# A change to a kernel

A Trainium2 kernel in Tile. Each change is traced through the code before it is run; then its result is given, and at the end why.

## The inputs

From the reference program:

~~~python
D_MODEL = 1024
BATCH = 1
SEQ = 512
DEPTH = 1
HEAD_DIM = 64
MIX_WIDTH = D_MODEL
N_HEADS_A = (MIX_WIDTH // 2) // HEAD_DIM
N_HEADS_B = (MIX_WIDTH // 2) // HEAD_DIM
D_NOPE = HEAD_DIM
D_ROPE = HEAD_DIM // 2
KV_RANK = 2 * HEAD_DIM
V_DIM = HEAD_DIM
IDX_HEADS = 8
IDX_DIM = HEAD_DIM
TOPK_MAX = 256
Q_BLOCK = 128
DILATED_PATTERNS = ((128, 1), (512, 4), (2048, 16))
CROSS_HEADS = 4
CROSS_HEAD_DIM = D_MODEL // CROSS_HEADS
MEM_TOKENS = 256
D_FF = 4 * D_MODEL
ROPE_THETA = 10000.0
NORM_EPS = 1e-6
IN_SIZES = (N_HEADS_A * D_NOPE,
            N_HEADS_A * D_ROPE,
            KV_RANK,
            D_ROPE,
            IDX_HEADS * IDX_DIM,
            IDX_DIM,
            IDX_HEADS,
            3 * N_HEADS_B * HEAD_DIM)
IN_COLS = 512 + 256 + 128 + 32 + 512 + 64 + 8 + 1536 if D_MODEL == 1024 else int(np.sum(IN_SIZES))
DEPTH_2 = 2
GRID_W = 64
CTX_LEN = 256
MIX_WIDTH_2 = D_MODEL
S5_WIDTH = (3 * MIX_WIDTH_2) // 4
S5_H = 16
S5_P = 64
CONV_K = 3
def setup_inputs(seed=0):
    out = dict(first_inputs(seed))
    for name, value in second_inputs(seed + 1).items():
        if name != "x":
            out[name + "_2"] = value
    return out
def setup_inputs(seed=0):
    import zlib
    import numpy as np
    out = dict(_drawn_inputs(seed))
    spreads = {}
    factors = {'norm_mix_g': 3.369,
     'kv_norm_g': 8.0,
     'norm_cross_g': 8.0,
     'norm_mem_g': 8.0,
     'norm_mlp_g': 3.66,
     'norm_final_g': 3.396,
     'ctx_2': 64.0,
     'c_ctx_2': 64.0,
     'norm_g_2': 8.0,
     'ada_b_2': 3.788,
     's5_lam_re_2': 64.0,
     's5_lam_im_2': 38.976,
     's5_log_step_2': 55.712,
     's5_b_re_2': 48.64,
     's5_b_im_2': 45.264,
     's5_c_re_2': 51.76,
     's5_c_im_2': 54.728,
     's5_d_2': 7.582,
     's5_glu_w_2': 2.945,
     's5_glu_b_2': 42.579,
     'pool_scale_2': 40.98,
     'final_g_2': 7.983}
    for name, (base, spread) in spreads.items():
        noise = np.random.default_rng([zlib.crc32(name.encode()), seed]).standard_normal(out[name].shape)
        drawn = base * np.exp(spread * noise) if base else spread * noise
        out[name] = __import__('jax').numpy.asarray(drawn.astype(out[name].dtype))
    for name, factor in factors.items():
        out[name] = (out[name] * factor).astype(out[name].dtype)
    return out
~~~

## The kernel

This version passes the check below. Parts that the changes do not touch are left out, as marked.

~~~python
import math
from itertools import chain
import numpy as np
import concourse.bass as bass
import concourse.tile as tile
from concourse import bacc, mybir
from concourse._compat import with_exitstack
from concourse.bass_utils import run_bass_kernel_spmd
from concourse.masks import make_identity
F32 = mybir.dt.float32
F32R = mybir.dt.float32r
AF = mybir.ActivationFunctionType
OP = mybir.AluOpType
AX = mybir.AxisListType
PSUM = bass.MemoryType.PSUM
S = 512
D = 1024
NB = S // 128
NEG = -1e30
TAKEN = -3e38
def shape_constants():
    f = np.float32
    c = {}
    def rope_tables(d):
        inv = np.power(f(10000.0), -np.arange(0, d, 2, dtype=f) / f(d)).astype(f)
        ang = (np.arange(S, dtype=f)[:, None] * inv[None, :]).astype(f)
        cos, sin = np.cos(ang), np.sin(ang)
        return np.concatenate([cos, cos], 1), np.concatenate([-sin, sin], 1)
# ... lines 29 to 67 left out
class Net:
    def __init__(self, ctx, tc, A, dbg=None):
        self.ctx, self.tc, self.nc, self.A = ctx, tc, tc.nc, A
        self._dbg = dbg or {}
        self.n = 0
    def dbg(self, name, ap):
        if name in self._dbg:
            self.nc.gpsimd.dma_start(self._dbg[name], ap)
    def nm(self, s):
        self.n += 1
        return f"{s}_{self.n}"
    def setup(self):
        ctx, tc, nc, A = self.ctx, self.tc, self.nc, self.A
        P = lambda name, bufs, **k: ctx.enter_context(tc.tile_pool(name=name, bufs=bufs, **k))
        self.const = P("const", 1)
        self.sm = P("sm", 8)
        self.wp = P("wp", 2)
        self.t4 = P("t4", 12)
        self.big = P("big", 9)
        self.ps = P("ps", 1, space=PSUM)
        self.dram = P("dram", 1, space=bass.MemoryType.DRAM)
        self.ident = self.const.tile([128, 128], F32, name="ident")
        make_identity(nc, self.ident)
        self.mhalf = self.const.tile([128, 1], F32, name="mhalf")
        nc.vector.memset(self.mhalf, -0.5)
        self.sides = []
        self.late = []
    def t4k(self, name):
        return self.t4.tile([128, D], F32, tag="t4", name=self.nm(name))
    def b8(self, name, shape, dtype=F32, pool=None):
        return (pool or self.big).tile(list(shape), dtype, tag="b8", name=self.nm(name))
    def wload(self, src, nk, cols, pool=False, tile=None):
        nc = self.nc
        if not isinstance(cols[0], tuple):
            cols = [cols]
        n = sum(b - a for a, b in cols)
        raw = self.wp.tile([128, nk, n], F32, tag="raw", name=self.nm("raw"))
        o = 0
        for a, b in cols:
            nc.sync.dma_start(raw[:, :, o:o + b - a], src[:, a:b].rearrange("(k p) n -> p k n", p=128))
            o += b - a
        tile = tile or (lambda what, *a: self.wp.tile(*a, tag=what, name=self.nm(what)))
        hi = tile("whi", [128, nk, n], F32R)
        nc.scalar.activation(hi, raw, AF.Copy)
        lo = tile("wlo", [128, nk, n], F32R)
        for k in range(0, nk, 2) if pool else ():
            nc.gpsimd.tensor_sub(lo[:, k:k + 2], raw[:, k:k + 2], hi[:, k:k + 2].bitcast(F32))
        if not pool:
            nc.vector.tensor_sub(lo, raw, hi.bitcast(F32))
        return hi, lo
    def bank(self, tag, bufs):
        return self.ps.tile([128, 512], F32, tag=tag, bufs=bufs, name=self.nm(tag))
    def mm(self):
        return self.bank("mm", 3)
    def trp(self):
        return self.bank("tr", 2)
    def behind(self, n=200):
        return self.tc.high_priority(offset=-n)
    def step(self):
        for side in self.sides:
            next(side, None)
    def after(self, n, f):
        self.late.append((n, f))
    def flush(self, all=False):
        late, self.late = self.late, []
        for n, f in late:
            if n == 1 or all:
                f()
            else:
                self.late.append((n - 1, f))
    def mm3(self, out, ks):
        nc = self.nc
        n = len(ks)
        for i, ((lh, ll), (rh, rl)) in enumerate(ks):
            nc.tensor.matmul(out, lh, rh, start=(i == 0), stop=False)
            nc.tensor.matmul(out, lh, rl, start=False, stop=False)
            nc.tensor.matmul(out, ll, rh, start=False, stop=(i == n - 1))
    def gemm_tok(self, hT, W, cols, evac, blocks=range(NB), pool=99, last=1, then=None, ready=()):
        nk = len(hT)
        nums = list(range(len(cols)))
        groups = [[n] for n in nums[:len(cols) - last]] + [nums[len(cols) - last:]]
        for g in groups:
            ws = [ready[n] if n < len(ready) else self.wload(W, nk, cols[n], n >= pool) for n in g]
            self.step()
            for i in blocks:
                for n, w in zip(g, ws):
                    c = cols[n]
                    self.tok(hT, w, i, c[0] if not isinstance(c[0], tuple) else c[0][0], evac)
                if then and g is groups[-1]:
                    then(i)
        if then:
            self.flush(True)
    def tok(self, hT, w, i, c, evac):
        wh, wl = w
        n = wh.shape[2]
        p = self.mm()[:, :n]
        t = slice(i * 128, i * 128 + 128)
        self.mm3(p, [((h[:, t], l[:, t]), (wh[:, k], wl[:, k])) for k, (h, l) in enumerate(hT)])
        self.flush()
        evac(i, c, n, p)
    def gemm_ch(self, hT, W, cols, evac, pool=99, first=0, ready=()):
        nk = len(hT)
        nt = hT[0][0].shape[1]
        nums = list(range(len(cols)))
        groups = ([(nums[:first], 2)] if first else []) + [([n], 1) for n in nums[first:]]
        for g, parts in groups:
            ws = [ready[n] if n < len(ready) else self.wload(W, nk, cols[n], n >= pool) for n in g]
            self.step()
            for q in range(parts):
                t = slice(q * nt // parts, (q + 1) * nt // parts)
                for n, (wh, wl) in zip(g, ws):
                    for m in range(wh.shape[2] // 128):
                        p = self.mm()[:, :nt // parts]
                        u = slice(m * 128, m * 128 + 128)
                        self.mm3(p, [((wh[:, k, u], wl[:, k, u]), (h[:, t], l[:, t])) for k, (h, l) in enumerate(hT)])
                        self.flush()
                        evac(cols[n][0] + m * 128, t, p)
    def row(self, ap, dst):
        self.nc.gpsimd.dma_start(dst, bass.AP(tensor=ap.tensor, offset=ap.offset, ap=[[0, 128], [1, dst.shape[1]]]))
        return dst
    def rms(self, x, n, junk, eps=1e-6):
        nc = self.nc
        ss = self.sm.tile([128, 1], F32, tag="ss", name=self.nm("ss"))
        nc.scalar.activation(junk, x, AF.Square, scale=1.0 / math.sqrt(n), accum_out=ss)
        r = self.sm.tile([128, 1], F32, tag="rinv", name=self.nm("rinv"))
        nc.gpsimd.tensor_scalar(r, ss, eps, 1.0, op0=OP.add, op1=OP.mult)
        nc.gpsimd.tensor_tensor(r, r, self.mhalf, op=OP.pow)
        return r
    def new_T(self, what, nk=8, nt=S, pool=None):
        per = 2048 // nt
        g = [(self.b8(what + "h", (128, per, nt), F32R, pool), self.b8(what + "l", (128, per, nt), F32R, pool))
             for _ in range(nk // per)]
        return g, [(h[:, k], l[:, k]) for h, l in g for k in range(per)]
    def to_T(self, h, parts, i, perm=False):
        nc = self.nc
        t = slice(i * 128, i * 128 + 128)
        per = parts[0][0].shape[1]
        nk = per * len(parts)
        for k0 in range(0, nk, 4):
            p = self.trp().rearrange("p (k t) -> p k t", t=128)
            for k in range(4):
                nc.tensor.transpose(p[:, k], h[:, (k0 + k) * 128:(k0 + k + 1) * 128], self.ident)
            hi, lo = parts[k0 // per]
            k = k0 % per
            if perm:
                f = lambda a: a[:, k:k + 4].rearrange("p a (k c) -> p a c k", k=8)[:, :, i * 16:i * 16 + 16]
                self.split(p.rearrange("p a (c k) -> p a c k", k=8), f(hi), f(lo))
            else:
                self.split(p, hi[:, k:k + 4, t], lo[:, k:k + 4, t])
    def split(self, src, hi, lo):
        self.nc.scalar.activation(hi, src, AF.Copy)
        self.nc.vector.tensor_sub(lo, src, hi.bitcast(F32))
    def norm_T(self, x, g, hT, i, shift=None, perm=False, wait=0):
        nc = self.nc
        h = self.t4k("h")
        r = self.rms(x, D, h)
        nc.vector.scalar_tensor_tensor(h, x, r, g, op0=OP.mult, op1=OP.mult)
        if shift is not None:
            nc.vector.tensor_add(h, h, shift)
        self.after(wait + 1, lambda: self.to_T(h, hT, i, perm))
        if not wait:
            self.flush()
    def gain_row(self, ap):
        return self.row(ap, self.t4k("gain"))
    def rope(self, src, dst, cos, sin, nh, d):
        nc = self.nc
        hd = d // 2
        n = nh * d
        t = self.t4k("rope")
        a = t[:, :n].rearrange("p (h d) -> p h d", d=d)
        b = t[:, 512:512 + n].rearrange("p (h d) -> p h d", d=d)
        nc.vector.tensor_mul(a, src, cos[:, None, :].to_broadcast([128, nh, d]))
        nc.vector.tensor_mul(b[:, :, :hd], src[:, :, hd:], sin[:, None, :hd].to_broadcast([128, nh, hd]))
        nc.vector.tensor_mul(b[:, :, hd:], src[:, :, :hd], sin[:, None, hd:].to_broadcast([128, nh, hd]))
        nc.vector.tensor_add(dst, a, b)
    def load_x(self):
        nc, A = self.nc, self.A
        x = []
        for i in range(NB):
            t = self.t4k("x")
            nc.sync.dma_start(t, A["x"][0, i * 128:(i + 1) * 128, :])
            x.append(t)
        return x
    def tr(self, srcs, dst, vec=False):
        nc = self.nc
        p = self.trp().rearrange("p (k t) -> p k t", t=128)[:, :len(srcs)]
        m = srcs[0].shape[1]
        for k, s in enumerate(srcs):
            nc.tensor.transpose(p[:m, k], s, self.ident)
        if vec:
            nc.vector.tensor_copy(dst, p[:m])
        else:
            nc.scalar.activation(dst, p[:m], AF.Copy)
    def proj(self):
        nc, A = self.nc, self.A
        W = A["w_in"][0]
        R3 = lambda p, d: p.rearrange("p (h d) -> p h d", d=d)
        ts = [slice(i * 128, i * 128 + 128) for i in range(NB)]
        g = self.gain_row(A["norm_mix_g"][0])
        hp, hT = self.new_T("hT")
        for i, x in enumerate(self.load_x()):
            self.norm_T(x, g, hp, i)
        tab = self.t4k("tab")
        rt = tab[:, :NB * 192].rearrange("p (i n) -> p i n", i=NB)
        nc.gpsimd.dma_start(rt, A["k_rope"].rearrange("(i p) n -> p i n", p=128))
        masks = self.t4k("masks")
        nc.gpsimd.dma_start(masks, A["k_masks"])
        self.dmask, self.cmask = masks[:, :512], masks[:, 512:]
        kvg = self.row(A["kv_norm_g"][0], tab[:, 768:896])
        c64 = [rt[:, i, 0:64] for i in range(NB)]
        s64 = [rt[:, i, 64:128] for i in range(NB)]
        c32 = [rt[:, i, 128:160] for i in range(NB)]
        s32 = [rt[:, i, 160:192] for i in range(NB)]
        kc = self.t4k("kc")
        ckvT, self.kiT = kc[:, :512], kc[:, 512:]
        self.kaT = [self.b8("kaT", (128, 4, 512)) for _ in range(2)]
        self.qaT = [self.b8("qaT", (128, 4, 512)) for _ in range(2)]
        self.kbT = self.b8("kbT", (128, 4, 512), pool=self.big2)
        self.qbT = self.b8("qbT", (128, 4, 512), pool=self.big2)
        self.va = self.b8("va", (128, NB, 512), pool=self.big2)
        self.vb = self.b8("vb", (128, NB, 512), pool=self.big2)
        self.madd = [self.cmask[:, 384:]] + [None] * 3
        iq = [None] + [self.t4k(f"iq{i}") for i in range(1, NB)]
        qiT = [None] + [R3(t[:, :512], 128) for t in iq[1:]]
        self.wi = [None] + [self.sm.tile([128, 8], F32, name=f"wi{i}", bufs=1) for i in range(1, NB)]
# ... lines 293 to 299 left out
        def sbuf(p, n):
            t = self.t4k("pe")
            nc.scalar.activation(t[:, :n], p, AF.Copy)
            return t[:, :n]
        def e_lat(i, c, n, p):
            p = sbuf(p, n)
            t = self.t4k("lat")
# ... lines 307 to 313 left out
            if i:
                nc.gpsimd.tensor_scalar(self.wi[i], p[:, 224:232], 8 ** -0.5 * 64 ** -0.5, 0.0, op0=OP.mult, op1=OP.add)
            def late():
                pp = self.trp()
                nc.tensor.transpose(pp[:, :128], ckv, self.ident)
                nc.tensor.transpose(pp[:32, 128:256], kr, self.ident)
                nc.tensor.transpose(pp[:, 256:384], t[:, 256:384], self.ident)
                nc.scalar.activation(kc.rearrange("p (a t) -> p a t", a=2)[:, :, ts[i]],
                                     pp.rearrange("p (a t) -> p a t", a=2)[:, :, :128], AF.Copy)
                for k in self.kaT:
                    nc.vector.tensor_copy(k[64:96, :, ts[i]], pp[:32, None, 128:256].to_broadcast([32, 4, 128]))
            self.after(1, late)
        def e_idx(i, c, n, p):
            if i == 0:
                return
            p = sbuf(p, n)
            t = self.t4k("qi")[:, :n]
            self.rope(R3(p, 64), R3(t, 64), c64[i], s64[i], 4, 64)
            h = (c - 928) // 128
            self.after(1, lambda: self.tr([t[:, :128], t[:, 128:]], qiT[i][:, h:h + 2]))
        self.gemm_tok(hT, W, [((768, 928), (1440, 1512))], e_lat)
        self.gemm_tok(hT, W, cols(928, 1440, 256), e_idx, blocks=range(1, NB))
        def e_b(dst, base):
            def f(i, c, n, p):
                h0 = (c - base) // 64
                t = self.t4k("qkb")[:, :256]
                self.rope(R3(sbuf(p, n), 64), R3(t, 64), c64[i], s64[i], 4, 64)
                self.step()
                self.after(1, lambda: self.tr([t[:, :128], t[:, 128:]], dst[:, h0 // 2:h0 // 2 + 2, ts[i]], vec=bool(i % 2)))
            return f
        def e_v(i, c, n, p):
            c -= 2536
            nc.scalar.activation(self.vb[:, i, c:c + n], p, AF.Copy)
            self.step()
        self.sides = [chain(*[self.index(i, qiT[i], iq[i][:, 512:]) for i in range(1, NB)])]
        self.gemm_tok(hT, W, cols(2024, 2536, 256), e_b(self.kbT, 2024), pool=0)
        self.gemm_tok(hT, W, cols(1512, 2024, 256), e_b(self.qbT, 1512), pool=0)
        self.gemm_tok(hT, W, cols(2536, 3048, 256), e_v, pool=0)
        self.ob = self.new_T("ob", nk=4)
        for i in range(NB):
            self.attend(i, 0)
        for _ in self.sides[0]:
            pass
        for a in range(4):
            p = self.mm()
            nc.tensor.matmul(p, wukT[:, a], ckvT, start=True, stop=True)
            k = self.kaT[a // 2]
            nc.scalar.activation(k[:64, 2 * (a % 2)], p[:64], AF.Copy)
            nc.vector.tensor_copy(k[:64, 2 * (a % 2) + 1], p[64:])
        for i in range(NB):
            p = self.mm()
            nc.tensor.matmul(p, ckvT[:, ts[i]], wuv.rearrange("p h v -> p (h v)"), start=True, stop=True)
            nc.scalar.activation(self.va[:, i], p, AF.Copy)
        def e_qr(i, c, n, p):
            t = self.t4k("qr")[:, :256]
            self.rope(R3(sbuf(p, n), 32), R3(t, 32), c32[i], s32[i], 8, 32)
            def late():
                pp = self.trp().rearrange("p (k t) -> p k t", t=128)
                for k in range(2):
                    nc.tensor.transpose(pp[:, k], t[:, k * 128:(k + 1) * 128], self.ident)
                for k in range(2):
                    for q in range(4):
                        dst, src = self.qaT[k][64:96, q, ts[i]], pp[q * 32:q * 32 + 32, k]
                        if q % 2:
                            nc.vector.tensor_copy(dst, src)
                        else:
                            nc.scalar.activation(dst, src, AF.Copy)
            self.after(1, late)
        def e_qn(c, t, p):
            q, h = self.qaT[c // 256], c // 64 % 4
            nc.scalar.activation(q[:64, h], p[:64], AF.Copy)
            nc.vector.tensor_copy(q[:64, h + 1], p[64:])
        self.gemm_tok(hT, W, [(512, 768)], e_qr, pool=0)
        self.gemm_ch(hT, W, cols(0, 512, 256), e_qn, pool=0)
        self.oa = self.new_T("oa", nk=4)
        for i in range(NB):
            self.attend(i, 1)
    def index(self, i, qiT, acc):
# ... lines 392 to 394 left out
        for h in range(8):
            p = self.bank("sc", 2)[:, :w]
            u = slice(64 * (h % 2), 64 * (h % 2) + 64)
            nc.tensor.matmul(p, qiT[u, h // 2], self.kiT[u, :w], start=True, stop=True)
            r = self.t4k("relu")[:, :w]
            nc.scalar.activation(r, p, AF.Relu)
# ... lines 401 to 404 left out
        for j in range(16):
            m8 = self.sm.tile([128, 8], F32, tag="m8", name=self.nm("m8"))
# ... lines 407 to 412 left out
    def soft(self, p, mask, scale, w):
        nc = self.nc
        t = self.t4k("soft")
        s, e = t[:, :w], t[:, 512:512 + w]
        st = self.sm.tile([128, 4], F32, tag="st", name=self.nm("st"))
        nc.vector.tensor_tensor_reduce(s, p, mask, scale=-scale, scalar=3e38, op0=OP.add, op1=OP.min,
                                       accum_out=st[:, 0:1])
        nc.scalar.activation(e, s, AF.Exp, bias=st[:, 0:1], scale=-1.0, accum_out=st[:, 1:2])
        nc.vector.reciprocal(st[:, 2:3], st[:, 1:2])
        nc.vector.tensor_scalar(e, e, st[:, 2:3], None, op0=OP.mult)
        return e
# ... lines 424 to 469 left out
    def add_to_x(self, i, c, n, p):
        self.nc.vector.tensor_add(self.x[i][:, c:c + n], p, self.x[i][:, c:c + n])
    def mem_norm(self):
        nc, A = self.nc, self.A
        g = self.gain_row(A["norm_mem_g"][0])
        mp, self.mT = self.new_T("mT", nt=256)
        for i in range(2):
            x = self.t4k("mem")
            nc.sync.dma_start(x, A["mem"][0, i * 128:(i + 1) * 128, :])
            self.norm_T(x, g, mp, i)
    def mem_path(self):
        nc, A = self.nc, self.A
        self.kcT = self.b8("kcT", (128, 8, 256), pool=self.big2)
        self.vc = self.b8("vc", (128, 2, 1024), pool=self.big2)
        W = A["w_kv_cross"][0]
        self.gemm_ch(self.mT, W, cols(0, D, 256), lambda c, t, p: nc.scalar.activation(self.kcT[:, c // 128], p, AF.Copy))
        self.gemm_tok(self.mT, W, cols(D, 2 * D, 256),
                      lambda i, c, n, p: nc.scalar.activation(self.vc[:, i, c - D:c - D + n], p, AF.Copy),
                      blocks=range(2), pool=0)
    def cross(self):
        nc, A = self.nc, self.A
        g = self.gain_row(A["norm_cross_g"][0])
        hp, hT = self.new_T("hc")
# ... lines 493 to 496 left out
        def e_q(c, t, p):
            k = c // 128
            nc.scalar.activation(qT[k // 4][:, k % 4], p, AF.Copy)
# ... lines 500 to 505 left out
        def weights(i, h):
            ts = slice(i * 128, i * 128 + 128)
            p = self.bank("sc", 2)[:, :256]
            for k in range(2):
                nc.tensor.matmul(p, qT[h // 2][:, 2 * (h % 2) + k, ts], self.kcT[:, 2 * h + k], start=(k == 0), stop=(k == 1))
            return self.soft(p, zero, 1.0 / 16, 256)
# ... lines 512 to 543 left out
        nc, A = self.nc, self.A
        hT = self.hm
# ... lines 546 to 554 left out
            def e_up(c, t, p):
                k = c // 128 % 4
                w = t.stop - t.start
                b = self.t4k("r")
                r, s = b[:, :w], b[:, 512:512 + w]
                nc.scalar.activation(r, p, AF.Relu)
                nc.gpsimd.tensor_mul(s, r, r)
                nc.scalar.activation(ap[0][:, k, t], r, AF.Square)
                nc.vector.tensor_sub(ap[1][:, k, t], s, ap[0][:, k, t].bitcast(F32))
# ... lines 564 to 566 left out
        for _ in self.sides.pop():
            pass
        return aT
    def first(self):
        A = self.A
        self.proj()
        self.x = self.load_x()
        self.vectors()
        self.sides = [self.ada()]
        self.gemm_tok(self.ob[1], A["w_out"][0][512:], cols(0, D, 512), self.add_to_x)
        self.mem_norm()
        self.cross()
    def ada(self):
        nc, A = self.nc, self.A
# ... lines 581 to 583 left out
        cond = self.const.tile([128, 2, 8], F32, name="cond")
        ones = self.const.tile([128, 32], F32, name="ones")
# ... lines 586 to 589 left out
        self.adaD = self.dram.tile([2, 6144], F32, name="adaD")
# ... lines 591 to 626 left out
    def ada_rows(self, v, layer):
        o = layer * 3072
        return self.row(self.adaD[v, o + D:o + 2 * D], self.t4k("G")), self.row(self.adaD[v, o:o + D], self.t4k("shift"))
    def chunk_major(self, p, UC, m0, n):
        nc = self.nc
        for m in range(128 // n):
            dst = UC[:n, :, m0 + m]
            src = p[m * n:(m + 1) * n].rearrange("p (g h) -> p g h", h=16)
            if m % 2:
                nc.vector.tensor_copy(dst, src)
            else:
                nc.scalar.activation(dst, src, AF.Copy)
    def ctx_norm(self):
        nc, A = self.nc, self.A
        G, shift = self.ada_rows(1, 0)
        hp, self.cT = self.new_T("cx", nt=256)
        for i in range(2):
            x = self.t4k("ctx")
            nc.sync.dma_start(x, A["ctx_2"][0, i * 128:(i + 1) * 128, :])
            self.norm_T(x, G, hp, i, shift, perm=True)
    def s5_inputs(self, hT, w, u, ctx):
        nc = self.nc
        n, nb = (32, 2) if ctx else (64, NB)
        UC = self.b8("UC", (128, 16, 8, 16))
# ... lines 651 to 664 left out
    def exp(self, x, scr, minus1):
        nc = self.nc
        V = nc.vector
# ... lines 668 to 684 left out
    def s5_load(self):
        nc, A = self.nc, self.A
        self.bb = bb = self.pp.tile([128, 2, 784], F32, tag="bb", bufs=1, name="bb")
        self.cp = cp = self.pp.tile([128, 2, 768], F32, tag="cp", bufs=1, name="cp")
# ... lines 689 to 708 left out
        self.ds = ds = self.pp.tile([64, 24], F32, tag="ds", bufs=1, name="ds")
# ... lines 710 to 715 left out
    def s5_tables(self):
        nc, A = self.nc, self.A
        V = nc.vector
        N = 48
# ... lines 720 to 731 left out
        R = lambda t: t.rearrange("p (g q) -> p g q", g=2)
# ... lines 733 to 769 left out
        pw = self.pp.tile([128, 864], F32, tag="pw", bufs=1, name="pw")[:, :864].rearrange("p (r e n) -> p r e n", r=2, e=9)
        kap = self.pp.tile([128, 2, 48], F32, tag="kap", bufs=1, name="kap")
# ... lines 772 to 786 left out
        self.s5A = self.const.tile([128, 2, 2, 24], F32, name="s5A")
        self.s5B = self.const.tile([128, 2, 2, 24], F32, name="s5B")
# ... lines 789 to 805 left out
    def s5_matrices(self, pw, kap):
        nc, A = self.nc, self.A
        P = nc.gpsimd
        V = nc.vector
        self.WinD = self.dram.tile([128, 24, 2, 2, 128], F32, name="WinD")
        self.ED = self.dram.tile([128, 24, 2, 2, 128], F32, name="ED")
        self.WD = self.dram.tile([48, 16, 240], F32, name="WD")
# ... lines 813 to 826 left out
        z0 = self.pp.tile([64, 24, 16], F32, tag="z0", bufs=1, name="z0")
        ds = self.ds
        for g in range(2):
            u = slice(32 * g, 32 * g + 32)
            V.tensor_mul(z0[u], self.ident[u, None, 32 * g:32 * g + 16].to_broadcast([32, 24, 16]),
                         ds[u, :, None].to_broadcast([32, 24, 16]))
        def cmul(e0, step, b, q, l0, n, minus):
            add, sub = (V.tensor_sub, V.tensor_add) if minus else (V.tensor_add, V.tensor_sub)
            lam, B, dst = [], [], []
# ... lines 836 to 887 left out
    def vectors(self):
        nc, A = self.nc, self.A
        t = self.t4k("vecs")[:32, :128]
        nc.gpsimd.dma_start(t[0:12], A["conv_w_2"][0].rearrange("k (a p) -> (k a) p", p=128))
        nc.gpsimd.dma_start(t[12:16], A["pool_scale_2"].rearrange("o (a p) -> (o a) p", p=128))
        nc.gpsimd.dma_start(t[16:22], A["s5_glu_b_2"].rearrange("o (a p) -> (o a) p", p=128))
        p = self.trp()
        nc.tensor.transpose(p[:, :22], t[:22], self.ident[:22, :22])
        v = self.const.tile([128, 22], F32, name="vecs")
        nc.vector.tensor_copy(v, p[:, :22])
        self.conv_w, self.pool_s, self.glu_b = v[:, 0:12], v[:, 12:16], v[:, 16:22]
    def prep(self):
        with self.tc.tile_pool(name="pp", bufs=7) as self.pp:
            yield from self.s5_load()
            tables = yield from self.s5_tables()
            yield
            yield
            yield from self.s5_matrices(*tables)
    def ptile(self, name):
        return self.pp.tile([128, 576], F32, tag="pp", name=self.nm(name))
    def nat(self, src, hi, lo):
        f = lambda a: a.rearrange("p (c k) -> p k c", k=8)
        return src.rearrange("p (k c) -> p k c", k=8), f(hi), f(lo)
    def gated(self, gate):
        nc = self.nc
        def f(i, c, n, p):
            t = self.t4k("gt")[:, :n]
            nc.vector.tensor_mul(t, p, gate[:, c:c + n])
            nc.vector.tensor_add(self.x[i][:, c:c + n], t, self.x[i][:, c:c + n])
        return f
    def even_in(self, aT, ws):
        nc, A = self.nc, self.A
        V = nc.vector
        W = A["even_w_in_2"][0]
        gf, G, shift = self.rows
        hp, hT = self.new_T("hl")
        def latent(i):
            x = self.x[i]
            self.dbg(f"x3{i}", x)
            r = self.rms(x, D, self.t4k("junk"))
            pos = self.t4k("pos")
            nc.sync.dma_start(pos, A["k_pos"][i * 128:(i + 1) * 128])
            V.scalar_tensor_tensor(x, x, r, gf, op0=OP.mult, op1=OP.mult)
            V.tensor_add(x, x, pos)
            self.dbg(f"xl{i}", x)
            self.norm_T(x, G, hp, i, shift, perm=True, wait=2 + 2)
        self.gemm_tok(aT, A["w_down"][0][7 * 512:], cols(0, D, 512), self.add_to_x, last=2, then=latent)
        U = [self.b8("U", (128, 16, 128)) for _ in range(3)]
        ws = ws + [self.wload(W, 8, (512, 768))]
        for ctx, h in ((True, self.cT), (False, hT)):
            for w, u in zip(ws, U):
                self.s5_inputs(h, w, u, ctx)
        return hT, U
    def even(self, hT, U, vpool):
        nc, A = self.nc, self.A
        V = nc.vector
        W = A["even_w_in_2"][0]
        St = vpool.tile([128, 96, 2, 2, 24], F32, name="St")
        fl = St.rearrange("p s d r g -> p (s d r g)")
        def steps(d, j0, dj, n, g0, gn, swap):
            a = ((95 - j0) * 96 + 48 if d else j0 * 96) + g0
            ap = [list(fl.ap[0]), [-96 * dj if d else 96 * dj, n], [-24 if swap else 24, 2], [1, gn]]
            return bass.AP(tensor=fl.tensor, offset=fl.offset + a + (24 if swap else 0), ap=ap)
        def tree(g0, gn):
            mt = [self.t4k("tree"), self.t4k("tree")]
            for lev in range(5):
                h = 1 << lev
                n = 16 // h
                for d in range(2):
# ... lines 957 to 964 left out
                    V.tensor_mul(m1, a, steps(d, h - 1, 2 * h, n, g0, gn, False))
                    V.tensor_mul(m2, b, steps(d, h - 1, 2 * h, n, g0, gn, True))
                    V.tensor_add(m1, m1, dst)
                    V.tensor_add(dst, m1, m2)
        for gp in range(24):
            o, l = divmod(gp, 8)
            if gp % 2 == 0:
                win = self.t4k("win").rearrange("p (j d r n) -> p j d r n", j=2, d=2, r=2)
                nc.sync.dma_start(win, self.WinD[:, gp:gp + 2])
            p = self.bank("sc", 2)[:, :384].rearrange("p (r n) -> p r n", r=4)
            for d in range(2):
                for r in range(2):
                    for g in range(2):
                        nc.tensor.matmul(p[64 * g:64 * g + 64, 2 * d + r], win[:, gp % 2, d, r, 64 * g:64 * g + 64],
                                         U[o][:, 8 * g + l, 32 * d:32 * d + 96], start=True, stop=True)
            dst = St[:, :, :, :, gp].rearrange("p s d r -> p (d r) s")
            if gp % 2 and gp < 16:
                V.tensor_copy(dst, p)
            else:
# ... lines 984 to 986 left out
        def at(j, swap=False):
            a0, a1 = j * 96, (95 - j) * 96 + 48
            ap = [list(fl.ap[0]), [a1 - a0, 2], [-24, 2] if swap else [24, 2], [1, 24]]
            return bass.AP(tensor=fl.tensor, offset=fl.offset + a0 + (24 if swap else 0), ap=ap)
        m1, m2 = self.t4k("scan")[:, :192].rearrange("p (m d r g) -> m p d r g", m=2, d=2, r=2)
        for j in range(32, 96):
            V.tensor_mul(m1, self.s5A, at(j - 1))
            V.tensor_mul(m2, self.s5B, at(j - 1, swap=True))
            V.tensor_add(m1, m1, at(j))
            V.tensor_add(at(j), m1, m2)
        sz = [self.b8("sz", (128, 4, 512)) for _ in range(2)]
        def e_z(c, ts, p):
            k = (c - D) // 128
            nc.scalar.activation(sz[k // 4][:, k % 4], p, AF.Silu)
        ub = [self.t4.tile([128, NB, 256], F32R, tag="t4", name=self.nm("ub")) for _ in range(2)]
        def pool_split(src, hi, lo):
            nc.scalar.activation(hi, src, AF.Copy)
            nc.gpsimd.tensor_sub(lo, src, hi.bitcast(F32))
        def e_ub(i, c, n, p):
            t = self.t4k("ubf")[:, :n]
            nc.scalar.activation(t, p, AF.Copy)
            pool_split(t, ub[0][:, i], ub[1][:, i])
        self.gemm_tok(hT, W, [(768, 1024)], e_ub, pool=0)
        self.gemm_ch(hT, W, cols(D, 2 * D, 256), e_z, pool=0)
        YCs = []
        for o in range(3):
            T = self.b8("T", (128, 16, 128))
            for k in range(8):
                src = bass.AP(tensor=self.WD.tensor, offset=self.WD.offset + o * 16 * 3840 + (7 - k) * 16,
                              ap=[[240, 16], [3840, 16], [1, 128]])
                nc.sync.dma_start(T[k * 16:(k + 1) * 16], src)
            YCs.append(self.t4k("YC").rearrange("p (k l h) -> p k l h", k=8, h=16))
            for l0 in (0, 4):
                p = self.bank("sc", 2).rearrange("p (l n) -> p l n", l=4)
                for l in range(4):
                    for g in range(2):
                        k = 8 * g + l0 + l
                        nc.tensor.matmul(p[64 * g:64 * g + 64, l], U[o][:, k, 32:96], T[:, k], start=True, stop=True)
                nc.scalar.activation(YCs[o][:, :, l0:l0 + 4].rearrange("p k l h -> p l k h"),
                                     p.rearrange("p l (k h) -> p l k h", h=16), AF.Copy)
        yp1, yT1 = self.new_T("y", nk=4)
        fw = self.t4k("fw")
        fb, cc = fw[:, 0:256].rearrange("p (m n) -> p m n", m=2), fw[:, 256:512]
        nc.gpsimd.memset(fb, 0.0)
        nc.gpsimd.dma_start(cc, A["k_chan"])
        for g in range(4):
            q = slice(64 * (g % 2), 64 * (g % 2) + 64)
            nc.gpsimd.dma_start(fb[q, g // 2, q], A["fnet_w_2"][0, g])
        p = self.trp()
        for tr in range(2):
            for m in range(2):
                k = 2 * tr + m
                nc.tensor.matmul(p[:, k * 128:(k + 1) * 128], cc[:, tr * 128:(tr + 1) * 128], fb[:, m], start=True, stop=True)
        w12 = fw[:, 512:1024]
        nc.scalar.activation(w12, p, AF.Copy)
        pq = []
        for tr in range(2):
            wh, wl = self.wload(A["k_dft"][tr], 4, (0, 512), True)
            t = self.t4k("pq")
            for m in range(2):
                p = self.mm()
                u = slice(m * 128, m * 128 + 128)
                self.mm3(p, [((ub[0][:, i, u], ub[1][:, i, u]), (wh[:, i], wl[:, i])) for i in range(NB)])
                nc.scalar.activation(t[:, m * 512:m * 512 + 512], p, AF.Copy)
            pq.append(t)
        for m in range(2):
            p = self.mm()
            for tr in range(2):
                k = 2 * tr + m
                nc.tensor.matmul(p, w12[:, k * 128:(k + 1) * 128], pq[tr][:, m * 512:(m + 1) * 512],
                                 start=(tr == 0), stop=(tr == 1))
            t = self.t4k("fy")[:, :512]
            nc.scalar.activation(t, p, AF.Copy)
            nc.gpsimd.tensor_mul(t, t, sz[1][:, 2 + m])
            pool_split(*self.nat(t, yp1[0][0][:, 2 + m], yp1[0][1][:, 2 + m]))
        ga = []
        for o in range(3):
            YC = YCs[o]
            for l0 in (0, 4):
                p = self.bank("sc", 2).rearrange("p (l n) -> p l n", l=4)
                for j in range(4):
                    l = l0 + j
                    gp = o * 8 + l
                    if j % 2 == 0:
                        E = self.t4k("E").rearrange("p (j d r n) -> p j d r n", j=2, d=2, r=2)
                        nc.sync.dma_start(E, self.ED[:, gp:gp + 2])
                    for d in range(2):
                        s0 = 1 if d else 31
                        for r in range(2):
                            for g in range(2):
                                q = slice(64 * g, 64 * g + 64)
                                nc.tensor.matmul(p[q, j], St[q, s0:s0 + 64, d, r, gp], E[q, j % 2, d, r],
                                                 start=(d == 0 and r == 0), stop=(d == 1 and r == 1))
                dst = YC[:, :, l0:l0 + 4].rearrange("p k l h -> p l k h")
                V.tensor_add(dst, p.rearrange("p l (k h) -> p l k h", h=16), dst)
            g_o = self.t4k("ga")
            ga.append(g_o)
            for k0 in (0, 4):
                p = self.trp()
                for k in range(4):
                    nc.tensor.transpose(p[:, k * 128:(k + 1) * 128], YC[:, k0 + k].rearrange("p l h -> p (l h)"), self.ident)
                nc.scalar.activation(g_o.rearrange("p (g k c) -> p k g c", g=2, k=8)[:, k0:k0 + 4],
                                     p.rearrange("p (k g c) -> p k g c", k=4, g=2), AF.Gelu_apprx_tanh)
        gT = []
        (gh, gl), = self.new_T("ga", nk=4)[0]
        gh2, gl2 = [self.t4.tile([128, 2, 512], F32R, tag="t4", name=self.nm("ga")) for _ in range(2)]
        for o, (hi, lo) in enumerate(((gh[:, 0:2], gl[:, 0:2]), (gh[:, 2:4], gl[:, 2:4]), (gh2, gl2))):
            self.split(ga[o].rearrange("p (g t) -> p g t", g=2), hi, lo)
            gT += [(hi[:, g], lo[:, g]) for g in range(2)]
        yp0, yT0 = self.new_T("y", nk=4)
        yp, yT = yp0 + yp1, yT0 + yT1
        def e_glu(c, ts, p):
            k = c // 128
            t = self.t4k("sg")[:, :512]
            nc.scalar.activation(t, p, AF.Sigmoid, bias=self.glu_b[:, k:k + 1])
            nc.gpsimd.tensor_mul(t, t, ga[k // 2][:, (k % 2) * 512:(k % 2) * 512 + 512])
            nc.gpsimd.tensor_mul(t, t, sz[k // 4][:, k % 4])
            hi, lo = yp[k // 4]
            self.split(*self.nat(t, hi[:, k % 4], lo[:, k % 4]))
        self.gemm_ch(gT, A["s5_glu_w_2"][0], cols(0, 768, 256), e_glu)
        return yT
    def odd(self, ye, big3):
        nc, A = self.nc, self.A
        V = nc.vector
        W = A["odd_w_in_2"][0]
        ws = [self.wload(W, 8, (0, 256), tile=lambda *a: self.b8(*a, pool=big3))]
        gate = self.row(self.adaD[0, 2 * D:3 * D], self.t4k("gate"))
        G, shift = self.ada_rows(0, 1)
        hp, hT = self.new_T("h2")
        self.gemm_tok(ye, A["even_w_out_2"][0], cols(0, D, 256), self.gated(gate), last=2,
                      then=lambda i: self.norm_T(self.x[i], G, hp, i, shift, wait=2))
        u = self.b8("pu", (128, NB, 512), pool=big3)
        def e_u(i, c, n, p):
            nc.scalar.activation(u[:, i, c:c + n], p, AF.Copy)
        self.gemm_tok(hT, W, cols(0, 512, 256), e_u, ready=ws)
        sz = [self.b8("sz", (128, 4, 512), pool=big3 if k else None) for k in range(2)]
        def e_z(c, ts, p):
            k = (c - 2048) // 128
            nc.scalar.activation(sz[k // 4][:, k % 4], p, AF.Silu)
        self.gemm_ch(hT, W, cols(2048, 3072, 256), e_z)
        yp, yT = self.new_T("y2", nk=4)
        yp2, yT2 = self.new_T("y2", nk=4, pool=big3)
        pw = self.t4k("poolw")[:, :512].rearrange("p (g n) -> p g n", g=4)
        nc.gpsimd.dma_start(pw, A["pool_w_2"][0].rearrange("g c d -> c g d"))
        for g in range(4):
            kp = self.t4k("band")[:, :576].rearrange("p (i n) -> p i n", i=NB)
            nc.gpsimd.dma_start(kp, A["k_pool"].rearrange("p (i g n) -> p i g n", i=NB, g=4)[:, :, g])
            p = self.mm()
            for i in range(NB):
                c0, c1 = max(i * 128 - 8, 0), min(i * 128 + 136, S)
                o = c0 - (i * 128 - 8)
                nc.tensor.matmul(p[:, c0:c1], u[:, i, g * 128:(g + 1) * 128], kp[:, i, o:o + c1 - c0],
                                 start=(i == 0), stop=(i == NB - 1), skip_group_check=True)
            t = self.t4k("pool")
            nc.scalar.activation(t[:, :512], p, AF.Copy)
            self.flush()
            def late(g=g, t=t):
                p = self.mm()
                nc.tensor.matmul(p, pw[:, g], t[:, :512], start=True, stop=True)
                V.scalar_tensor_tensor(t[:, 512:], p, self.pool_s[:, g:g + 1], sz[0][:, g], op0=OP.mult, op1=OP.mult)
                self.split(t[:, 512:], yp[0][0][:, g], yp[0][1][:, g])
            self.after(1, late)
        cg = self.b8("cg", (128, 4, 512))
        cv = self.b8("cv", (128, 4, 512))
        def e_c(c, ts, p):
            nc.scalar.activation(cg[:, c // 128 - 4], p, AF.Copy)
        def e_x(c, ts, p):
            k = c // 128 - 8
            t = self.t4k("conv")
            o = cv[:, k]
            V.memset(t[:, 0:1], 0.0)
            V.memset(t[:, 513:514], 0.0)
            V.tensor_mul(t[:, 1:513], p, cg[:, k])
            w = lambda j: self.conv_w[:, 4 * j + k:4 * j + k + 1]
            nc.scalar.activation(o, t[:, 1:513], AF.Copy, scale=w(1))
            V.scalar_tensor_tensor(o, t[:, 0:512], w(0), o, op0=OP.mult, op1=OP.add)
            V.scalar_tensor_tensor(o, t[:, 2:514], w(2), o, op0=OP.mult, op1=OP.add)
            nc.gpsimd.tensor_mul(o, o, sz[1][:, k])
        def e_b(c, ts, p):
            k = c // 128 - 12
            t = self.t4k("yd")[:, :512]
            V.tensor_mul(t, p, cv[:, k])
            self.split(t, yp2[0][0][:, k], yp2[0][1][:, k])
        self.gemm_ch(hT, W, cols(512, 1024, 256), e_c)
        self.gemm_ch(hT, W, cols(1024, 1536, 256), e_x)
        self.gemm_ch(hT, W, cols(1536, 2048, 256), e_b)
        gate = self.row(self.adaD[0, 3072 + 2 * D:3072 + 3 * D], self.t4k("gate"))
        self.gemm_tok(yT + yT2, A["odd_w_out_2"][0], cols(0, D, 256), self.gated(gate), last=2)
    def finish(self):
        nc, A = self.nc, self.A
        g = self.gain_row(A["final_g_2"])
        for i in range(NB):
            t = self.t4k("out")
            r = self.rms(self.x[i], D, t)
            nc.vector.scalar_tensor_tensor(t, self.x[i], r, g, op0=OP.mult, op1=OP.mult)
            nc.sync.dma_start(A["out"][0, i * 128:(i + 1) * 128, :], t)
    def run(self):
        tc = self.tc
        self.setup()
        with tc.tile_pool(name="big2", bufs=4) as self.big2:
            self.first()
        aT = self.mlp()
        with tc.tile_pool(name="wx", bufs=2) as wx:
            held = lambda what, *a: wx.tile(*a, tag=what, name=self.nm(what))
            ws = [self.wload(self.A["even_w_in_2"][0], 8, c, True, held) for c in cols(0, 512, 256)]
            S = self.even_in(aT, ws)
        with tc.tile_pool(name="st", bufs=1) as vpool:
            ye = self.even(*S, vpool)
        with tc.tile_pool(name="big3", bufs=4) as big3:
            self.odd(ye, big3)
        self.finish()
def cols(a, b, n):
    return [(c, min(c + n, b)) for c in range(a, b, n)]
NAMES = ("x mem norm_mix_g w_in kv_norm_g w_uk w_uv w_out norm_cross_g norm_mem_g w_q_cross w_kv_cross w_o_cross "
         "norm_mlp_g w_up w_down norm_final_g c_2 ctx_2 c_ctx_2 norm_g_2 ada_w_2 ada_b_2 even_w_in_2 even_w_out_2 "
         "s5_lam_re_2 s5_lam_im_2 s5_log_step_2 s5_b_re_2 s5_b_im_2 s5_c_re_2 s5_c_im_2 s5_d_2 s5_glu_w_2 s5_glu_b_2 "
         "fnet_w_2 odd_w_in_2 odd_w_out_2 pool_w_2 pool_scale_2 conv_w_2 final_g_2").split()
@with_exitstack
def tile_kernel(ctx, tc, A):
    Net(ctx, tc, A).run()
def kernel(**inputs):
    arrays = {n: np.asarray(inputs[n]) for n in NAMES}
    arrays.update(shape_constants())
    nc = bacc.Bacc("TRN2", target_bir_lowering=False, num_devices=1)
    A = {n: nc.dram_tensor(n + "_dram", list(a.shape), mybir.dt.from_np(a.dtype), kind="ExternalInput").ap()
         for n, a in arrays.items()}
    A["out"] = nc.dram_tensor("out_0_dram", [1, S, D], F32, kind="ExternalOutput").ap()
    with tile.TileContext(nc) as tc:
        tile_kernel(tc, A)
    r = run_bass_kernel_spmd(nc, [{n + "_dram": a for n, a in arrays.items()}], core_ids=[0])
    return r.results[0]["out_0_dram"]
~~~

## The check

Each version is built for the chip and then run in the instruction-level simulator with its race detector on. The run must end, and the outputs must be finite and agree with the reference within bounds. A version can fail by a data race, a semaphore race, a deadlock, NaN or inf, wrong values, a read of memory that it has not written, or a refusal by the build. The simulator fills memory that was never written with NaN and refuses most reads of bytes that still belong to an earlier tile. Tile gives a tile its slot at its first write; tiles of one tag take their slots in the order in which the code first writes them, while other ready work may be reordered; a deadlock over slots is found when the kernel is built. The race detector takes semaphore waits and drains, with what follows from them, as order. Queue order serves between TensorE's matmuls and transposes, except in the row-tile case below; on another engine it does not order a compute instruction's write after an earlier compute instruction's read, whatever the distance. It also counts as data races, when nothing orders them, two engines on one PSUM bank and 32-partition quadrant, reads included; two matmuls from different row tiles of one tiling mode into one bank and quadrant; and two Pool instructions in which different Q7 cores both read or both write the same 16 partitions, the cores being counted from each operand's start partition. A wait on an engine's compute instruction covers its earlier compute instructions. Most reads of SBUF or PSUM bytes last written under another tensor's name are refused, padding included.

## Change 1, to the kernel above

~~~diff
--- before.py
+++ after.py
@@ -223,7 +223,7 @@
         r = self.rms(x, D, h)
         nc.vector.scalar_tensor_tensor(h, x, r, g, op0=OP.mult, op1=OP.mult)
         if shift is not None:
-            nc.vector.tensor_add(h, h, shift)
+            (nc.gpsimd if i < NB - 1 else nc.vector).tensor_add(h, h, shift)
         self.after(wait + 1, lambda: self.to_T(h, hT, i, perm))
         if not wait:
             self.flush()
@@ -331,7 +331,7 @@
             self.rope(R3(p, 64), R3(t, 64), c64[i], s64[i], 4, 64)
             h = (c - 928) // 128
             self.after(1, lambda: self.tr([t[:, :128], t[:, 128:]], qiT[i][:, h:h + 2]))
-        self.gemm_tok(hT, W, [((768, 928), (1440, 1512))], e_lat)
+        self.gemm_tok(hT, W, [((768, 928), (1440, 1512))], e_lat, pool=0)
         self.gemm_tok(hT, W, cols(928, 1440, 256), e_idx, blocks=range(1, NB))
         def e_b(dst, base):
             def f(i, c, n, p):
@@ -1007,23 +1007,8 @@
             nc.scalar.activation(t, p, AF.Copy)
             pool_split(t, ub[0][:, i], ub[1][:, i])
         self.gemm_tok(hT, W, [(768, 1024)], e_ub, pool=0)
-        self.gemm_ch(hT, W, cols(D, 2 * D, 256), e_z, pool=0)
-        YCs = []
-        for o in range(3):
-            T = self.b8("T", (128, 16, 128))
-            for k in range(8):
-                src = bass.AP(tensor=self.WD.tensor, offset=self.WD.offset + o * 16 * 3840 + (7 - k) * 16,
-                              ap=[[240, 16], [3840, 16], [1, 128]])
-                nc.sync.dma_start(T[k * 16:(k + 1) * 16], src)
-            YCs.append(self.t4k("YC").rearrange("p (k l h) -> p k l h", k=8, h=16))
-            for l0 in (0, 4):
-                p = self.bank("sc", 2).rearrange("p (l n) -> p l n", l=4)
-                for l in range(4):
-                    for g in range(2):
-                        k = 8 * g + l0 + l
-                        nc.tensor.matmul(p[64 * g:64 * g + 64, l], U[o][:, k, 32:96], T[:, k], start=True, stop=True)
-                nc.scalar.activation(YCs[o][:, :, l0:l0 + 4].rearrange("p k l h -> p l k h"),
-                                     p.rearrange("p l (k h) -> p l k h", h=16), AF.Copy)
+        zc = cols(D, 2 * D, 256)
+        self.gemm_ch(hT, W, zc[3:], e_z, pool=0)
         yp1, yT1 = self.new_T("y", nk=4)
         fw = self.t4k("fw")
         fb, cc = fw[:, 0:256].rearrange("p (m n) -> p m n", m=2), fw[:, 256:512]
@@ -1059,6 +1044,23 @@
             nc.scalar.activation(t, p, AF.Copy)
             nc.gpsimd.tensor_mul(t, t, sz[1][:, 2 + m])
             pool_split(*self.nat(t, yp1[0][0][:, 2 + m], yp1[0][1][:, 2 + m]))
+        self.gemm_ch(hT, W, zc[:3], e_z, pool=0)
+        YCs = []
+        for o in range(3):
+            T = self.b8("T", (128, 16, 128))
+            for k in range(8):
+                src = bass.AP(tensor=self.WD.tensor, offset=self.WD.offset + o * 16 * 3840 + (7 - k) * 16,
+                              ap=[[240, 16], [3840, 16], [1, 128]])
+                nc.sync.dma_start(T[k * 16:(k + 1) * 16], src)
+            YCs.append(self.t4k("YC").rearrange("p (k l h) -> p k l h", k=8, h=16))
+            for l0 in (0, 4):
+                p = self.bank("sc", 2).rearrange("p (l n) -> p l n", l=4)
+                for l in range(4):
+                    for g in range(2):
+                        k = 8 * g + l0 + l
+                        nc.tensor.matmul(p[64 * g:64 * g + 64, l], U[o][:, k, 32:96], T[:, k], start=True, stop=True)
+                nc.scalar.activation(YCs[o][:, :, l0:l0 + 4].rearrange("p k l h -> p l k h"),
+                                     p.rearrange("p l (k h) -> p l k h", h=16), AF.Copy)
         ga = []
         for o in range(3):
             YC = YCs[o]
~~~

### Trace

1. The hunks, in order.
 - `norm_T`: the shift add moves to `nc.gpsimd` for `i < 3`. It touches `h` and `shift`, both t4 tiles in SBUF.
 - `proj`: the e_lat gemm gets `pool=0`, so its `wlo` is made by GpSimd. Tag "wlo" in wp.
 - `even`, first part: the z gemm is cut to `zc[3:]`, and the YC block (three T in tag "b8", "sc" banks, three YC in t4) is removed here.
 - `even`, second part: after the "fy" loop come `gemm_ch(hT, W, zc[:3], e_z, pool=0)` and then the YC block.

2. Shift add on GpSimd. `h` is written by the VectorE `scalar_tensor_tensor`, then read and written by `nc.gpsimd.tensor_add(h, h, shift)`, then read by the transposes in `to_T`. All operands are fp32 in SBUF, with 128 partitions starting at 0, so each Q7 core keeps its own 16 partitions in every operand. No PSUM operand reaches Pool. Tile places the cross-engine waits from the accesses to `h`. Callers that pass a shift are `ctx_norm` (i = 0, 1), `latent` and `odd` (i = 0..3; i = 3 stays on VectorE). This is legal.

3. e_lat with `pool=0`. The columns sum to 160 + 72 = 232 and nk = 8. The loop `for k in range(0, nk, 2) if pool` writes `lo[:, 0:2]`, `2:4`, `4:6`, `6:8`, which covers the tile. `raw` and `hi` are SBUF tiles with partitions from 0. Every byte of `lo` that `mm3` reads is written, so nothing remains open here.

4. The split of z, by index. `zc` = (1024,1280), (1280,1536), (1536,1792), (1792,2048). For `zc[3:]`, `k = (c - D) // 128` is 6 and 7, so `sz[1][:, 2]` and `sz[1][:, 3]` are written. The fy loop reads `sz[1][:, 2 + m]` for m = 0, 1, exactly those. `zc[:3]` gives k = 0..5: `sz[0][:, 0:4]` and `sz[1][:, 0:2]`, read only in `e_glu`. No unwritten data is read.

5. Does tag "b8" of `self.big` still fit? The pool is `P("big", 9)`. Tiles live when the fy loop begins:
 - `hT`: `new_T("hl")` has nt = 512, per = 4, nk = 8, so two groups of hi and lo, 4 tiles. It is now still to be read by `gemm_ch(hT, W, zc[:3], ...)`.
 - `U`: 3 tiles, still to be read by `U[o][:, k, 32:96]` in the moved YC block.
 - `sz[1]`: first written by `zc[3:]`, 1 tile, read to the end of `e_glu`.
 That makes 8. `sz[0]` has no write yet, so it holds no slot.

6. The fy loop, m = 0. `pool_split(*self.nat(t, yp1[0][0][:, 2 + m], yp1[0][1][:, 2 + m]))` first writes the hi tile of "y" (`new_T("y", nk=4)`: one group, 2 tiles, pool None, thus big). That is slot 9 of 9. The GpSimd write of the lo tile then needs a tenth.

7. Can one of the nine be released without that write?
 - The y hi tile is read by the later `e_glu`-side consumers through `yT` in `odd`, so it stays.
 - `sz[1]` waits for the GLU evacuation.
 - `hT` needs all the matmuls of `zc[:3]`: 3 weight loads × 2 outputs = 6 "mm" tiles over 3 banks. Each bank is freed by `e_z`, and the first `e_z` writes `sz[0]`. Its first write follows the y lo tile's in code order, so it cannot take a slot earlier. After three banks the matmuls stop, and every hT tile still has readers in the last outputs.
 - `U` needs the T tiles, which are also "b8" and come later still in first-write order.

8. Could reordering rescue this? Even if `sz[0]` could pass y lo, it would need a tenth slot itself, and T likewise. Every candidate sits behind a full pool, so the cycle does not depend on the schedule.

9. Check of the count against the old order. There all of z ran first: 4 + 3 + 2 = 9, just full. hT's last read preceded T and y, which then took its four slots. The old order closes and the new one needs 10 at the same capacity. `aT`, `cT` and `UC` have no reader after this point and are not counted.

10. Remaining places. The moved YC block uses "sc" banks of the same shape, with its evacuations on ScalarE. YC is written before the E loop's `V.tensor_add(dst, ..., dst)` reads it. fy's `w12`, `pq` and `ub` no longer coexist with the three YC tiles, so t4 pressure falls there.

11. Weighing. The Pool moves and the index split hold. The "b8" tag asks for a tenth slot at the first write of y lo, while hT and U wait on work behind it. The forecast is a slot deadlock found while the kernel is built, ahead of any simulated fault.

Verdict before the run: it deadlocks (chance of passing: 4 in 100).

### Result

The version deadlocked.

~~~text
DeadlockException: Deadlock detected!
Tile yl_1616_10150 (needed by I-10243, InstTensorTensor from kernel.py::1004) is waiting for a slot of tag 'b8' of pool 'big' (bufs=9); all of that tag's slots are held by U_1515_8719, U_1516_8720, U_1517_8721, hlh_1461_8463, hlh_1463_8465, hll_1462_8464, hll_1464_8466, sz_1596_9960, yh_1615_10149.
Tile whi_1696_10806 (needed by I-10807, InstActivation from kernel.py::111) is waiting for a slot of tag 'whi' of pool 'wp' (bufs=2); all of that tag's slots are held by whi_1641_10315, whi_1646_10376.
Tile mm_1644_10348 (needed by I-10349, InstMatmult from kernel.py::142) is waiting for a slot of tag 'mm' of pool 'ps' (bufs=3); all of that tag's slots are held by mm_1638_10261, mm_1639_10287, mm_1643_10322.
Tile raw_1709_10916 (needed by I-10917, InstDMACopy from kernel.py::107) is waiting for a slot of tag 'raw' of pool 'wp' (bufs=2); all of that tag's slots are held by raw_1695_10804, raw_1702_10860.
If the tiles on a line above must be live at the same time, raise bufs= for their tag or give some of them another tag.
  line 1216, in kernel: with tile.TileContext(nc) as tc:
~~~

## Trying a fix

Steps 5 to 7 found it. The nine `b8` holders are the four `hl` tiles, three U, `sz_1596` and `yh_1615`; `yl_1616` is the tenth. The waiting `mm_1644` is the fourth output bank of `zc[:3]`, behind `mm_1638`, `mm_1639` and `mm_1643`, as step 7 counts.

~~~diff
--- before.py
+++ after.py
@@ -1035,4 +1035,5 @@
                 nc.scalar.activation(t[:, m * 512:m * 512 + 512], p, AF.Copy)
             pq.append(t)
+        self.gemm_ch(hT, W, zc[:3], e_z, pool=0)
         for m in range(2):
             p = self.mm()
@@ -1045,5 +1046,4 @@
             nc.gpsimd.tensor_mul(t, t, sz[1][:, 2 + m])
             pool_split(*self.nat(t, yp1[0][0][:, 2 + m], yp1[0][1][:, 2 + m]))
-        self.gemm_ch(hT, W, zc[:3], e_z, pool=0)
         YCs = []
         for o in range(3):
~~~

With `zc[:3]` before the fy loop, hT, U and both sz tiles fill nine slots, and hT's last matmuls release four before y hi and lo are written. U, sz and y then hold seven, leaving two for the three T in turn. The YC block stays moved. In t4, x, ub, fw, pq and the fy tiles number at most twelve, and z evacuation needs none. A different schedule could still expose a hidden race, but passing is likely. Chance of passing: 88 in 100.

The patched version passed the check.

The run confirms that the slot cycle is gone and that the whole patched version, which was not run on a chip, passes; it proves neither the Pool edits nor the t4 count alone. The patch cures the fault. It gives up only the place of `zc[:3]` behind the fy loop in the code; `zc[3:]` still comes first and the YC block stays moved. Putting `zc[:3]` directly after `zc[3:]`, before the DFT matmuls, would be another place, which was not run.

## Why change 1 failed

The deciding rule is the check's text: a tile gets its slot at its first write, and tiles of one tag are first written in code order. So `sz[0]` could not go ahead of y hi and take the ninth slot to let the z evacuation run. Before the change, all of z preceded the first write of y, so hT's last reads stood ahead of that write and its four slots could be released without it.

On a chip. The build stops while the instructions are being ordered, so no program exists and nothing reaches a chip.

The trace in hindsight. The forecast of the trace was right, and steps 5 to 7 decided it.

Step 9 is loose in "T and y, which then took its four slots": three T and two y are five tiles, so at least one of them reused a slot that a U or an earlier T had left. The total of 9 before them stands. Its "the new one needs 10" is false: y lo asks for the tenth slot, but `sz[0]` must then be written while hT, U, `sz[1]` and both y tiles are still live, so the changed order needs 4 + 3 + 2 + 2 = 11, and a tenth slot alone would not have ended the deadlock. Its remark on `UC` rests on the left-out part of `s5_inputs`; the message settles it, since no UC, aT or cT tile holds a slot.

The failing build never reached the simulator, so it could not test steps 2 and 3 in full. The patched version keeps both edits and passed as a whole, which agrees with those steps but does not test either edit alone.

To carry over. When a consumer of a long-lived tile is moved behind the first write of another tile of the same tag, count the tag's live tiles at that write and at each later first write of the tag up to the moved consumer's end. Then check whether any release depends on a first write that comes later in code order.
